# A change to a kernel

A Trainium2 kernel in raw Bass. Each change is traced through the code before it is run; then its result is given, and at the end why.

## The inputs

From the reference program:

~~~python
D_MODEL = 1024
BATCH = 1
SEQ = 1024
DEPTH = 1
ML_WIDTH = D_MODEL // 2
ML_HEADS = 4
ML_HEAD_DIM = ML_WIDTH // ML_HEADS
ML_CHUNK = 128
G_WIDTH = D_MODEL // 4
G_HEADS = 4
G_HEAD_DIM = G_WIDTH // G_HEADS
G_CHUNK = 128
C_WIDTH = D_MODEL // 4
C_GROUPS = 4
CONV_WIDTH = 31
MIX_WIDTH = ML_WIDTH + G_WIDTH + C_WIDTH
P_IN = 4 * ML_WIDTH + 2 * ML_HEADS + 2 * G_WIDTH + 2 * C_WIDTH
N_EXPERTS = 16
N_GROUPS = 4
EXPERTS_PER_GROUP = N_EXPERTS // N_GROUPS
TOP_K = 2
D_EXPERT = D_MODEL // 2
DEEPNORM_ALPHA = (2.0 * DEPTH) ** 0.25
DEEPNORM_BETA = (8.0 * DEPTH) ** -0.25
LN_EPS = 1e-5
kernel_name = "hybrid_mlstm_gmlp_conv_groupmoe_deepnorm"
~~~

The reference program's inputs, by name, type and shape:

~~~text
x: float32 [1, 1024, 1024]
w_in: float32 [1, 1024, 3080]
b_in: float32 [1, 3080]
mlstm_norm_w: float32 [1, 512]
gmlp_norm_w: float32 [1, 256]
gmlp_norm_b: float32 [1, 256]
gmlp_ws: float32 [1, 4, 128, 128]
gmlp_bs: float32 [1, 4, 128]
conv_w: float32 [1, 31, 256]
conv_b: float32 [1, 256]
conv_norm_w: float32 [1, 256]
conv_norm_b: float32 [1, 256]
w_out: float32 [1, 1024, 1024]
ln1_w: float32 [1, 1024]
ln1_b: float32 [1, 1024]
router_w: float32 [1024, 16]
router_b: float32 [16]
w_gate: float32 [1, 16, 1024, 512]
w_up: float32 [1, 16, 1024, 512]
w_down: float32 [1, 16, 512, 1024]
ln2_w: float32 [1, 1024]
ln2_b: float32 [1, 1024]
~~~

## The kernel

This version passes the check below. Parts that the changes do not touch are left out, as marked.

~~~python
from contextlib import ExitStack
import concourse.bass as bass
import numpy as np
from concourse import mybir
F32 = mybir.dt.float32
F32R = mybir.dt.float32r
I32 = mybir.dt.int32
BF16 = mybir.dt.bfloat16
ALU = mybir.AluOpType
AF = mybir.ActivationFunctionType
AX = mybir.AxisListType
P = 128
D = 1024
SEQ = 1024
KC = D // P
T = SEQ // P
# ... lines 17 to 23 left out
NE = 16
NG = 4
EG = NE // NG
DE = 512
FC = DE // P
ALPHA = 2.0 ** 0.25
LN_EPS = 1e-5
ML_EPS = 1e-6
# ... lines 32 to 38 stand in the diff
C_GV = C_GU + GW
C_CA = C_GV + GW
GROUPS = [(C_GATE, 2 * HEADS + GW), (C_GV, GW), (C_CA, 2 * CW), (C_Q, MLW), (C_K, MLW), (C_V, MLW), (C_O, MLW)]
JOBS = 8
# ... lines 43 to 48 stand in the diff
        self.c, self.n, self.r, self.b = c, n, r, n % 2
    def plus(self, d):
        n = self.n + d
        return Chunk(self.c + d, n, self.r + (n // 2 - self.n // 2))
def chunk_steps(eng, step, own=None):
# ... lines 54 to 78 left out
    def link(self, ins):
        self.eng.wait_ge(self.sem, self.done(ins))
# ... lines 81 to 85 left out
def hybrid_kernel(nc, x, w_in, b_in, mlstm_norm_w, gmlp_norm_w, gmlp_norm_b, gmlp_ws, gmlp_bs,
# ... lines 87 to 89 left out
    with ctx:
        def sb(name, shape, dt=F32):
            return ctx.enter_context(nc.sbuf_tensor(name, shape, dt))
        def sem(name):
            return ctx.enter_context(nc.semaphore(name))
# ... lines 95 to 97 left out
        out_tiles = out[0].rearrange("(t p) n -> t p n", p=P)
# ... lines 99 to 103 left out
        k_dram = dram("k_scratch", (SEQ, MLW))
        v_dram = dram("v_scratch", (SEQ, MLW))
        og_dram = dram("og_scratch", (SEQ, MLW))
        hb_dram = dram("hb_scratch", (SEQ, GW))
        q_dram = dram("q_scratch", (P, HEADS, SEQ))
        nm_dram = dram("nm_scratch", (T * HEADS, P))
        x1_dram = dram("x1_scratch", (P + SEQ, D))
        acc_dram = dram("sum_scratch", (P + SEQ, D))
        gate_dram = dram("gate_scratch", (P + SEQ, NE))
# ... lines 113 to 121 left out
        arena = sb("arena", [P, 12352 + 2048])
        stage = arena[:, 0:12288].rearrange("p (s n) -> p s n", s=UNITS)
# ... lines 124 to 130 left out
        def at(phase, *shape):
            n = int(np.prod(shape))
            o = used[phase]
            used[phase] = o + n
            assert used[phase] <= NF, (phase, used[phase])
            v = work[:, o:o + n]
            if len(shape) == 2:
                v = v.rearrange("p (a b) -> p a b", a=shape[0])
            elif len(shape) == 3:
                v = v.rearrange("p (a b c) -> p a b c", a=shape[0], b=shape[1])
            return v
        ident = sb("ident", [P, P])
        tri = sb("tri", [P, P])
        ones = sb("ones", [P, P])
        small = sb("small", [P, SMALL])
        small_used = [0]
        def sm(*shape):
            n = int(np.prod(shape))
            o = small_used[0]
            small_used[0] = o + n
            assert o + n <= SMALL, o + n
            v = small[:, o:o + n]
            if len(shape) == 2:
                v = v.rearrange("p (a b) -> p a b", a=shape[0])
            elif len(shape) == 3:
                v = v.rearrange("p (a b c) -> p a b c", a=shape[0], b=shape[1])
            return v
        NC_ = T * HEADS
        uS = sm(NC_)
        w4 = sm(4, NC_)
        logits = sm(T, NE)
        cols = sm(80)
# ... lines 163 to 166 left out
        slot = sm(2, T)
        st_a = sm(T, 6)
        mv_a = sm(T, 2)
        rs_a = sm(T)
        st_b = sm(HEADS, 6)
        mv_b = sm(HEADS, 2)
        rs_b = sm(HEADS)
        den = sm(HEADS)
# ... lines 175 to 182 stand in the diff
        i_desc = sm(NE)
        i_thr = sm(T - 1)
        i_tok = sm(1)
        tok1 = sb("tile_tokens", [P, 1], I32)[:, :]
        tok_gate = sb("tile_gates", [P, 1], I32)[:, :]
        tok_out = sb("tile_sums", [P, 1], I32)[:, :]
        parts = sb("slot_parts", [P, 2, 2, T], I32)
# ... lines 190 to 195 stand in the diff
        mlw = at("a", MLW)
        gnw = at("a", 2, GW)
        wsT = at("a", HEADS, P)
        ev = at("a", 4, 512)
# ... lines 200 to 239 left out
        ones_bf = whole[:, 2 * T * (P + 64) + T * NE:2 * T * (P + 64) + T * NE + P]
# ... lines 241 to 245 left out
        more_than = at("c", NE, T - 1)
        partf = at("c", 2, 2, T)
        hot_tile = at("c", 2 * T, 32)
        tok_sum = at("c", 64)
# ... lines 250 to 255 stand in the diff
        first_sum = at("c", 2)
        hot_first = hot_hi.rearrange("p i n -> p (i n)").rearrange("p (t n) -> p t n", n=P)
        used["d"] = 3072
        sil = at("d", DE)
        hid = at("d", DE)
        xe = at("d", D)
        ys = at("d", D)
        ln2 = at("d", 2, D)
        psum = ctx.enter_context(nc.psum_tensor("banks", [P, 8, 512], F32))
        def bank(i):
            return psum[:, i, :]
# ... lines 267 to 280 left out
        st_full = [sem(f"stage{i}_loaded") for i in range(UNITS)]
# ... lines 282 to 289 left out
        dve_own, act_own = sem("dve_own"), sem("act_own")
# ... lines 291 to 303 left out
        fin_std = sem("ln2_deviation")
# ... lines 305 to 319 left out
        xw_hi, xw_lo, xw_used = sem("expert_hi"), sem("expert_lo"), sem("expert_units_used")
        idx_ready, xe_in, xeT_ps, xe_hi, xe_lo = (
            sem(n) for n in ("tile_tokens_ready", "rows_gathered", "rows_transposed", "rows_hi", "rows_lo"))
# ... lines 323 to 326 left out
        gates_ready, gates_out, gate_idx_ready, gate_in, sum_index_ready, out_idx_ready, acc_done = (
            sem(n) for n in ("gates_ready", "gates_stored", "gate_tokens_ready", "gates_gathered", "sum_index_ready",
                             "tile_sums_ready", "sums_complete"))
        gate_ps, up_ps, sil_sb, hid_sb, hidT_ps, hr_hi, hr_lo, y_ps, y_sb, y_out = (
            sem(n) for n in ("gate_ready", "up_ready", "silu_ready", "hidden_ready", "hidden_transposed", "hidden_hi",
                             "hidden_lo", "down_ready", "down_copied", "down_stored"))
        fin_stats, bias_ready, fin_diag, fin_ps, out_ready, stored = (
            sem(n) for n in ("ln2_stats", "bias_parts_ready", "ln2_scales_ready", "result_summed", "result_ready", "stored"))
        block = ctx.enter_context(nc.Block())
        waits_passed = sem("waits_passed")
        def wait_apart(eng, signal, count):
            eng.wait_ge(signal, count)
            eng.sem_inc(waits_passed, 1)
# ... lines 340 to 348 left out
        BEFORE = [staged_count(n) // 16 for n in (32, 33, 34, 35, 20, 21, 22, 23)] + [2] * 4
        O_BANK = (2, 3, 4, 2, 3, 4, 6, 7)
        def unit_source(e, u):
            if u < 8:
                return (gate_v, up_v)[u // 4][bass.ds(e, 1), :, 2 * (u % 4):2 * (u % 4) + 2, :].rearrange("e p k n -> p (e k) n")
            a, f = divmod(u - 8, 2)
            return down_v[bass.ds(e, 1), :, a, f, :].rearrange("e p n -> p (e n)")
# ... lines 356 to 361 left out
        def wait_unit_used(eng, u, e, g):
            if u % 4 == 3:
                eng.wait_ge((gate_ps, up_ps, y_ps)[u // 4], (2 * g + 2) if u // 4 == 1 else (g + 1))
            else:
                eng.wait_ge(xw_used, e * 9 + (u // 4) * 3 + u % 4 + 1)
        def each_tile(eng, regs, body, own=None):
            g_reg, low, high = (eng.alloc_register(f"{regs}_{n}") for n in ("tile", "counts", "later_counts"))
            eng.reg_mov(g_reg, 0)
            for i, reg in enumerate((low, high)):
                eng.reg_mov(reg, eng.value_load(ntiles[0:1, i:i + 1], min_val=0, max_val=WORD))
            if own:
                own.settle()
            def one(e, last, more):
                if own:
                    own.settle()
                body(e, eng.snap(g_reg, min_val=0, max_val=TILES_MAX - 1), last, more)
                if own:
                    own.settle()
                eng.reg_add(g_reg, g_reg, 1)
            def expert(e, more):
                extra = eng.snap(eng.snap(low) & (T - 1), min_val=0, max_val=T - 1)
                eng.reg_mov(low, (eng.snap(low) >> 3) + ((eng.snap(high) & (T - 1)) << 21))
                eng.reg_mov(high, eng.snap(high) >> 3)
                with eng.If(extra > 0):
                    with eng.Fori(0, extra):
                        one(e, False, more)
                one(e, True, more)
            with eng.Fori(0, NE - 1) as i:
                expert(eng.snap(i, min_val=0, max_val=NE - 2), True)
            expert(NE - 1, False)
            if own:
                own.settle()
            return eng.snap(g_reg, min_val=NE, max_val=TILES_MAX)
        def load_unit(sp, e, u):
            sp.dma_start(unit_slot(u), unit_source(e, u)).then_inc(st_full[u], 16)
        def sp_experts(sp):
            sp.wait_ge(lg_ps, PRIMED + T)
            sp.wait_ge(x1_out, PRIMED + 32 * T)
            for u in range(8, UNITS):
                load_unit(sp, 0, u)
            sp.wait_ge(gates_ready, 1)
            sp.dma_start(gate_dram[P:P + SEQ, :].rearrange("(t p) e -> p t e", p=P), rt[:, 2]).then_inc(gates_out, 16)
            with sp.Fori(1, NE) as i:
                e = sp.snap(i, min_val=1, max_val=NE - 1)
                for u in range(UNITS):
                    sp.wait_ge(xw_lo, UNITS * (e - 1) + u + 1)
                    load_unit(sp, e, u)
            sp.wait_ge(xw_lo, UNITS * NE)
# ... lines 410 to 421 stand in the diff
        bias_sum = arena[0:3, 9728 + D:9728 + 2 * D]
        scales = [sil[:, i * P:(i + 1) * P] for i in range(2)]
        def pool_experts(pool, own):
            def gather(j):
                pool.wait_ge(xe_in, 16 * j)
                pool.tensor_copy(tok1, tok[:, bass.ds(j, 1)]).then_inc(idx_ready, 1)
                pool.wait_ge(xeT_ps, j)
                wait_apart(pool, idx_ready, j)
                pool.indirect_dma_start(out=xe, out_offset=None, in_=x1_dram,
                                        in_offset=bass.IndirectOffsetOnAxis(ap=tok1, axis=0)).then_inc(xe_in, 16)
            def gather_gates(j, first=False):
                if not first:
                    pool.wait_ge(gate_in, 16 * j)
                pool.tensor_copy(tok_gate, tok[:, bass.ds(j, 1)]).then_inc(gate_idx_ready, 1)
                wait_apart(pool, gate_idx_ready, j + 1)
                pool.indirect_dma_start(out=gate_rows, out_offset=None, in_=gate_dram,
                                        in_offset=bass.IndirectOffsetOnAxis(ap=tok_gate, axis=0)).then_inc(gate_in, 16)
            def add_rows(g):
                pool.wait_ge(y_out, ADDED + 16 * g)
                pool.tensor_copy(tok_out, tok_sums[:, bass.ds(g, 1)]).then_inc(out_idx_ready, 1)
                pool.wait_ge(y_sb, PRIMED + g + 1)
# ... lines 443 to 454 stand in the diff
            pool.indirect_dma_start(out=xe, out_offset=None, in_=x1_dram,
                                    in_offset=bass.IndirectOffsetOnAxis(ap=tok1, axis=0)).then_inc(xe_in, 16)
            pool.wait_ge(tok_ready, 1)
            gather(1)
            pool.wait_ge(gates_out, 16)
            gather_gates(0, True)
            for i, src in enumerate((ln2_w[0], ln2_b[0])):
                pool.dma_start(ln2[:, i, :], src.partition_broadcast(P)).then_inc(y_out, 16)
# ... lines 463 to 472 stand in the diff
            flat = disp.rearrange("p t e -> p (t e)")
            pe.matmul(bank(0)[:, 0:n], stri, flat, start=True, stop=False)
            for j in range(1, T):
                pe.matmul(bank(0)[:, j * NE:n], ones_bf, flat[:, 0:n - j * NE], start=False, stop=(j == T - 1))
            for t in range(T):
                last = pe.matmul(bank(1)[:, 0:NE], ones_bf, disp[:, t, :], start=(t == 0), stop=(t == T - 1))
# ... lines 479 to 483 left out
            def transpose_rows(j):
                pe.wait_ge(xe_in, j * 16 + 16)
                for k in range(KC):
                    last = pe.transpose(psum[:, 4 + k // 4, (k % 4) * P:(k % 4 + 1) * P], xe[:, k:D:KC], ident[:, :])
                last.then_inc(xeT_ps, 1)
            def transpose_hidden(g, a):
                pe.wait_ge(hid_sb, 2 * g + a + 1)
                for f in range(2):
                    last = pe.transpose(bank(hidT_bank[a])[:, f * P:(f + 1) * P], hid[:, a * DH2 + f:(a + 1) * DH2:2], ident[:, :])
                last.then_inc(hidT_ps, 1)
            def body(e, g, last_tile, more):
                pe.wait_ge(xe_lo, g + 1)
                for k in range(KC):
                    if k % 2 == 0:
                        pe.wait_ge(xw_lo, e * UNITS + k // 2 + 1)
                    for i, (hx, hw) in enumerate(PASSES):
                        last = pe.matmul(bank(0), XR[:, hx, k, :], wg[:, hw, k, :], start=(k == 0 and i == 0), stop=(k == KC - 1 and i == 2))
                    if last_tile and k % 2 == 1 and k < KC - 1:
                        last.then_inc(xw_used, 1)
                last.then_inc(gate_ps, 1)
                for a in range(2):
                    for k in range(KC):
                        if a == 0 and k % 2 == 0:
                            pe.wait_ge(xw_lo, e * UNITS + 4 + k // 2 + 1)
                        if a == 1 and k == KC // 2:
                            transpose_hidden(g, 0)
                        for i, (hx, hw) in enumerate(PASSES):
                            last = pe.matmul(bank(up_bank[a])[:, 0:DH2], XR[:, hx, k, :], wu[:, hw, k, a * DH2:(a + 1) * DH2],
                                             start=(k == 0 and i == 0), stop=(k == KC - 1 and i == 2))
# ... lines 513 to 519 stand in the diff
                    if f % 2 == 0:
                        pe.wait_ge(hr_lo, 2 * g + f // 2 + 1)
                    pe.wait_ge(xw_lo, e * UNITS + 8 + f + 1)
                    for i, (hx, hw) in enumerate(PASSES):
                        for half in range(2):
                            last = pe.matmul(bank(2 + half), HR[:, hx, f, :], wd[:, hw, f, half * 512:half * 512 + 512],
                                             start=(f == 0 and i == 0), stop=(f == FC - 1 and i == 2))
                    if last_tile and f < FC - 1:
                        last.then_inc(xw_used, 1)
                last.then_inc(y_ps, 1)
            pe.wait_ge(xe_in, 16)
            for k in range(KC):
                last = pe.transpose(psum[:, 4 + k // 4, (k % 4) * P:(k % 4 + 1) * P], xe[:, k:D:KC], ident[:, :])
                if k == KC // 2 - 1:
                    last.then_inc(first_T, 1)
            last.then_inc(xeT_ps, 1)
            pe.wait_ge(hot_ready, 1)
            for i in range(2 * T):
                last = pe.matmul(bank(2)[:, 0:64], hot_lo[:, i, :], hot_hi[:, i, :], start=(i == 0), stop=(i == 2 * T - 1))
            last.then_inc(tok_ps, 1)
            pe.wait_ge(ntiles_ready, 1)
# ... lines 541 to 554 stand in the diff
            if before:
                wait_unit_used(act, u, *before)
            act.activation(unit_split(u, 0), unit_slot(u), AF.Copy).then_inc(xw_hi, 1)
        def expert_lo(dve, e, u, count):
            dve.wait_ge(xw_hi, count)
            dve.tensor_tensor(unit_split(u, 1), unit_slot(u), unit_split(u, 0).bitcast(F32), ALU.subtract).then_inc(xw_lo, 1)
        def act_experts(act, own):
# ... lines 562 to 565 left out
            for u in range(4, UNITS):
                split_hi(0, u, None)
            def rows_hi(j):
                act.wait_ge(xeT_ps, j + 1)
                act.activation(XR[:, 0], psum[:, 4:6, :].rearrange("p a (k n) -> p (a k) n", n=P), AF.Copy).then_inc(xe_hi, 1)
            for half, transposed, signal in ((0, first_T, first_hi), (1, xeT_ps, xe_hi)):
                act.wait_ge(transposed, 1)
                act.activation(XR[:, 0, half * 4:half * 4 + 4, :], bank(4 + half).rearrange("p (k n) -> p k n", n=P), AF.Copy).then_inc(signal, 1)
            def hidden_hi(g, a):
                act.wait_ge(hidT_ps, 2 * g + a + 1)
                act.activation(HR[:, 0, 2 * a:2 * a + 2], bank(hidT_bank[a])[:, 0:DH2].rearrange("p (f n) -> p f n", f=2), AF.Copy).then_inc(hr_hi, 1)
            def body(e, g, last_tile, more):
                def split(*units):
                    if last_tile and more:
                        for u in units:
                            split_hi(e + 1, u, (e, g))
                act.wait_ge(gate_ps, g + 1)
                act.activation(sil, bank(0), AF.Silu).then_inc(sil_sb, 1)
                split(0, 1)
                hidden_hi(g, 0)
# ... lines 586 to 591 stand in the diff
                act.wait_ge(y_ps, g + 1)
                act.wait_ge(y_out, ADDED + g * 16)
                act.wait_ge(gate_in, g * 16 + 16)
                act.activation(ys, psum[:, 2:4, :].rearrange("p a n -> p (a n)"), AF.Copy,
                               scale=gate_rows[:, bass.ds(e, 1)]).then_inc(y_sb, 1)
# ... lines 597 to 611 stand in the diff
            def grp(v):
                return v.rearrange("p t (g e) -> p (t g) e", g=NG)
            def over(v, n):
                return v.unsqueeze(2).to_broadcast([P, T, n])
            dve.wait_ge(rt_exp, 1)
# ... lines 617 to 625 left out
            def first_max(dst, src, desc, n):
                own.link(dve.tensor_reduce(mx, src, AX.X, ALU.max))
                own.link(dve.tensor_tensor(dst, src, over(mx, n), ALU.is_equal))
                own.link(dve.tensor_tensor(dst, dst, desc.unsqueeze(1).to_broadcast([P, T, n]), ALU.mult))
                own.link(dve.tensor_reduce(mx, dst, AX.X, ALU.max))
                own.link(dve.tensor_tensor(dst, dst, over(mx, n), ALU.is_equal))
# ... lines 632 to 638 left out
            own.link(dve.tensor_scalar(gsel, gsel, 1.0, -NEG, ALU.subtract, ALU.mult))
# ... lines 640 to 650 left out
            dve.tensor_tensor(hot_first, i_lo.unsqueeze(1).to_broadcast([P, T, P]), over(first_key, P), ALU.is_equal).then_inc(first_hot_ready, 1)
# ... lines 652 to 654 left out
            dve.scalar_tensor_tensor(tok1, first_sum[:, 1:2], float(P), first_sum[:, 0:1], ALU.mult, ALU.add).then_inc(first_tok_ready, 1)
# ... lines 656 to 658 left out
            dve.scalar_tensor_tensor(rtv(2), rtv(2), 1.0 / ALPHA, over(mx, NE), ALU.mult, ALU.mult).then_inc(gates_ready, 1)
# ... lines 660 to 662 left out
            own.link(dve.tensor_scalar(cnt[:, 2, :], cnt[:, 1, :], 1.0, float(P), ALU.add, ALU.mult))
            own.link(dve.memset(cnt[:, 4, :], 0.0))
            own.link(dve.tensor_tensor_scan(cnt[:, 3, :], cnt[:, 2, :], cnt[:, 4, :], 0.0, ALU.add, ALU.add))
            own.link(dve.tensor_tensor(cnt[:, 4, :], cnt[:, 3, :], cnt[:, 2, :], ALU.subtract))
# ... lines 667 to 670 left out
            own.link(dve.tensor_scalar(parts[:, 0], sloti[:, :, :], P - 1, None, ALU.bitwise_and))
            own.link(dve.tensor_scalar(parts[:, 1], sloti[:, :, :], 7, None, ALU.logical_shift_right))
            own.link(dve.tensor_copy(partf, parts[:, :, :, :]))
            dve.tensor_tensor(hot_lo, i_lo.unsqueeze(1).to_broadcast([P, 2 * T, P]),
                              partf[:, 0].rearrange("p a t -> p (a t)").unsqueeze(2).to_broadcast([P, 2 * T, P]), ALU.is_equal)
            own.link(dve.tensor_tensor(hot_tile, i_lo[:, 0:32].unsqueeze(1).to_broadcast([P, 2 * T, 32]),
                                       partf[:, 1].rearrange("p a t -> p (a t)").unsqueeze(2).to_broadcast([P, 2 * T, 32]), ALU.is_equal))
# ... lines 678 to 685 left out
            for half, copied, signal in ((0, first_hi, first_lo), (1, xe_hi, xe_lo)):
                dve.wait_ge(copied, 1)
                dve.tensor_tensor(XR[:, 1, half * 4:half * 4 + 4, :], bank(4 + half).rearrange("p (k n) -> p k n", n=P),
                                  XR[:, 0, half * 4:half * 4 + 4, :].bitcast(F32), ALU.subtract).then_inc(signal, 1)
            dve.wait_ge(tok_ps, 1)
            own.link(dve.tensor_copy(tok_sum, bank(2)[:, 0:64]))
# ... lines 692 to 698 stand in the diff
                dve.wait_ge(xe_hi, j + 1)
                dve.tensor_tensor(XR[:, 1], psum[:, 4:6, :].rearrange("p a (k n) -> p (a k) n", n=P), XR[:, 0].bitcast(F32),
                                  ALU.subtract).then_inc(xe_lo, 1)
            for u in range(4, UNITS):
                split_lo(0, u)
            dve.wait_ge(ntiles_ready, 1)
            def hidden(g, a):
                half = slice(a * DH2, (a + 1) * DH2)
                dve.wait_ge(up_ps, 2 * g + a + 1)
                dve.wait_ge(sil_sb, g + 1)
                dve.tensor_tensor(hid[:, half], sil[:, half], bank(up_bank[a])[:, 0:DH2], ALU.mult).then_inc(hid_sb, 1)
            def hidden_lo(g, a):
# ... lines 711 to 721 stand in the diff
                hidden(g, 1)
# ... lines 723 to 755 stand in the diff
                sp.dma_start(stage[:, t, :], x_tiles[t]).then_inc(st_full[t], 16)
            load_x_tile(0)
            n = 0
            for c0, width in GROUPS:
                for u in range(4):
# ... lines 761 to 764 left out
                    sp.dma_start(staged_unit(n)[:, 0:2 * width].rearrange("p (k n) -> p k n", k=2),
                                 win_v[:, 2 * u:2 * u + 2, c0:c0 + width]).then_inc(st_full[staged_slot(n)], 16)
# ... lines 767 to 770 left out
            def load_wout(ks):
                for k in ks:
                    sp.dma_start(stage[:, WOUT_SLOT[k], :], wout_v[k]).then_inc(st_full[WOUT_SLOT[k]], 16)
# ... lines 774 to 776 left out
            for rows_out in (x1_dram, acc_dram):
# ... lines 778 to 780 left out
            def load_kqv(ch):
                c, b = ch.c, ch.b
                rng = bass.ds(c * P, P)
# ... lines 784 to 786 left out
            def load_nm(ch):
                sp.dma_start(nm[ch.b], nm_dram[bass.ds(ch.c * HEADS, HEADS), :].partition_broadcast(P)).then_inc(nm_in[ch.b], 16)
            def load_og_hb(ch):
                b, rng = ch.b, bass.ds(ch.c * P, P)
                sp.dma_start(hbin[b], hb_dram[rng, :]).then_inc(og_hb_in[b], 16)
                sp.dma_start(og[b], og_dram[rng, :].rearrange("p (h n) -> p h n", h=HEADS)).then_inc(og_hb_in[b], 16)
            def load_x(ch):
                sp.dma_start(xin[ch.b], x[0][bass.ds(ch.c * P, P), :]).then_inc(x_in[ch.b], 16)
            def store_x1(ch):
                sp.wait_ge(x1_ready, ch.c + 1)
                for rows_out in (x1_dram, acc_dram):
                    sp.dma_start(rows_out[bass.ds(P + ch.c * P, P), :], x1s).then_inc(x1_out, 16)
# ... lines 799 to 847 left out
        def _(pool):
            own = Links(pool, sem("pool_own"), "pool_links")
            for s in (lg_read, x1_out, x1T_ps, lg_ps, y_sb):
                pool.sem_inc(s, PRIMED)
            pool.memset(ones[:, :], 1.0)
            own.link(pool.memset(ident[:, :], 0.0))
            pool.affine_select(out=ident[:, :], in_=ident[:, :], compare_op=ALU.not_equal, fill=1.0, base=0,
# ... lines 855 to 857 left out
            for i in range(NE // 2):
                pool.memset(place[:, i:i + 1], float(T ** i))
# ... lines 860 to 873 left out
            def weigh_v(ch):
# ... lines 875 to 878 left out
                pool.tensor_tensor(vw, vau[b], w4[:, 0, bass.ds(ch.c * HEADS, HEADS)].unsqueeze(2).to_broadcast([P, HEADS, DH + 1]),
# ... lines 880 to 922 left out
        def _(pe):
            pe.wait_ge(made, 2)
            def transpose_x(t):
                pe.wait_ge(st_full[t], 16)
# ... lines 927 to 929 left out
                for k in range(KC):
                    last = pe.transpose(psum[:, b + k // 4, (k % 4) * P:(k % 4 + 1) * P], stage[:, t, k:D:KC], ident[:, :])
                last.then_inc(xt_ready, 1)
            def group(g, width, features, turn=0, first=False, jobs=range(JOBS)):
                for j in jobs:
# ... lines 935 to 937 left out
                    for k in range(KC):
                        if j == 0 and k % 2 == 0:
                            pe.wait_ge(w_lo, g * 4 + k // 2 + 1)
                        for i, (hx, hw) in enumerate(PASSES):
                            if features:
                                f, half = (j // 2 + turn) % 4, j % 2
                                last = pe.matmul(b, wc[:, hw, k, f * P:(f + 1) * P], xT[:, hx, k, half * 512:half * 512 + 512],
# ... lines 945 to 958 left out
            for h in range(HEADS):
                pe.transpose(bank(4)[:, h * P:(h + 1) * P], wsl[:, h, :], ident[:, :])
            pe.wait_ge(small_in, 16 * SMALL_LOADS)
            pe.transpose(bank(5)[:, 0:80], packed, ident[0:80, 0:80]).then_inc(ws_ready, 1)
# ... lines 963 to 968 left out
            pe.transpose(bank(5)[0:NC_, 128:256], uS, ident[:, :])
            pe.transpose(bank(5)[0:NC_, 256:384], gt[:, 6, :], ident[:, :]).then_inc(g_uT, 1)
            group(3, GROUPS[3][1], True)
            pe.wait_ge(g_cm, 1)
            pe.transpose(bank(5)[:, 384:384 + NC_], gT[0:NC_, 0, :], ident[0:NC_, 0:NC_])
            pe.transpose(bank(5)[0:1, 448:448 + NC_], gT[0:NC_, 1, 0:1], ident[0:NC_, 0:NC_]).then_inc(g_back, 1)
# ... lines 975 to 1001 left out
            pe.transpose(bank(5)[0:NC_, 0:P], gt[:, 0, :], ident[:, :]).then_inc(g_nmT, 1)
            def channel_sums(src, signal):
                for half in range(2):
                    for f in range(2):
                        last = pe.matmul(bank(6 + half), ones[:, :], src[:, f, half * 512:half * 512 + 512], start=(f == 0), stop=(f == 1))
# ... lines 1007 to 1011 left out
            def transpose_k(ch):
# ... lines 1013 to 1015 left out
                for h in range(HEADS):
                    last = pe.transpose(bank(0)[:, h * P:(h + 1) * P], kin[ch.b][:, h, :], ident[:, :])
# ... lines 1018 to 1024 left out
            def numerators(ch):
# ... lines 1026 to 1034 left out
                for h in range(HEADS):
                    o = (h % 2) * (DH + 1)
                    pe.matmul(psum[:, 4 + h // 2, o:o + DH + 1], qin[b][:, h, :], C[:, h, :], start=True, stop=True)
                for h in range(HEADS):
                    o = (h % 2) * (DH + 1)
                    last = pe.matmul(psum[:, 2 + h // 2, o:o + DH + 1], nm[b][:, h, :], vau[b][:, h, :], start=True, stop=True)
                last.then_inc(ii_ps, 1)
            def state_products(ch):
                pe.wait_ge(vw_sb, ch.c + 1)
                pe.wait_ge(inter_sb, ch.c + 1)
                for h in range(HEADS):
                    o = (h % 2) * (DH + 1)
                    last = pe.matmul(psum[:, 4 + h // 2, o:o + DH + 1], kin[ch.b][:, h, :], vw[:, h, :], start=True, stop=True)
                last.then_inc(state_ps, 1)
            def out_projection(ch, half, ks):
                if half == 0:
                    pe.wait_ge(xr_lo, ch.c + 1)
                if ch.n == 0 and ks[0] == 0:
                    pe.wait_ge(proj_read, 7 * JOBS - 1 + half)
                if ks[0] == 0 and ch.n >= 1:
                    pe.wait_ge(y_summed, 2 * ch.c - 1 + half)
                for k in ks:
                    if ch.n == 0 and half == 0:
                        pe.wait_ge(w_lo, 28 + k + 1)
                    for i, (hx, hw) in enumerate(PASSES):
                        last = pe.matmul(bank(6 + half), XRb[ch.b][:, hx, k, :], wo[:, hw, k, half * 512:half * 512 + 512],
# ... lines 1061 to 1063 left out
            def transpose_x1(ch):
# ... lines 1065 to 1074 left out
                for k in range(KC):
# ... lines 1076 to 1078 left out
                    last = pe.transpose(psum[:, 2 + k // 4, (k % 4) * P:(k % 4 + 1) * P], x1s[:, k * P:(k + 1) * P], ident[:, :])
# ... lines 1080 to 1090 left out
            def transpose_h(ch):
# ... lines 1092 to 1096 left out
                for h in range(HEADS):
                    pe.transpose(bank(0)[:, h * P:(h + 1) * P], ha[:, h, :], ident[:, :])
                for k in range(2):
                    last = pe.transpose(bank(1)[:, k * P:(k + 1) * P], hbin[ch.b][:, k * P:(k + 1) * P], ident[:, :])
# ... lines 1101 to 1149 left out
        def _(act):
            own = Links(act, act_own, "act_links")
            def x_hi(t):
                act.wait_ge(xt_ready, t + 1)
                b = 4 + 2 * (t % 2)
                act.activation(xT[:, 0, :, t * P:(t + 1) * P], psum[:, b:b + 2, :].rearrange("p a (k n) -> p (a k) n", n=P),
                               AF.Copy).then_inc(xt_hi, 1)
            def split_hi(g, u):
                n, width = 4 * g + u, GROUPS[g][1]
                act.wait_ge(st_full[staged_slot(n)], staged_count(n))
# ... lines 1160 to 1163 left out
                act.activation(wc[:, 0, 2 * u:2 * u + 2, 0:width],
                               staged_unit(n)[:, 0:2 * width].rearrange("p (k n) -> p k n", k=2), AF.Copy).then_inc(w_hi, 1)
# ... lines 1166 to 1170 left out
            for g in range(2):
# ... lines 1172 to 1179 left out
                if g == 0:
                    own.link(act.activation(gt[:, 0, :].rearrange("p (t h) -> p t h", t=T), gates[:, :, HEADS:2 * HEADS], AF.Abs))
                    own.link(act.activation(gt[:, 0, :], gt[:, 0, :], AF.Exp, scale=-1.0))
                    act.activation(gt[:, 1, :], gt[:, 0, :], AF.Ln, bias=1.0).then_inc(g_ln, 1)
# ... lines 1184 to 1188 left out
            own.link(act.activation(rs_a, mv_a[:, :, 1], AF.Ln, bias=LN_EPS))
# ... lines 1190 to 1202 left out
            act.activation(gT[0:NC_, 2, :], bank(5)[0:NC_, 0:P], AF.Copy).then_inc(g_nm, 1)
            def copy_kT(ch):
                act.wait_ge(kT_ps, ch.c + 1)
                act.activation(kT, bank(0).rearrange("p (h n) -> p h n", h=HEADS), AF.Copy).then_inc(kT_sb, 1)
# ... lines 1207 to 1215 left out
            own.link(act.activation(cv[:, 0, :], psum[:, 6:8, :].rearrange("p a n -> p (a n)"), AF.Ln, scale=1.0 / CW, bias=LN_EPS))
            act.activation(cv[:, 0, :], cv[:, 0, :], AF.Exp, scale=-0.5).then_inc(cv_rstd, 1)
            def split_wout(ks):
                for k in ks:
                    s = WOUT_SLOT[k]
                    act.wait_ge(st_full[s], 16 * BEFORE[s])
# ... lines 1222 to 1225 left out
                    act.activation(wo[:, 0, k, :], stage[:, s, :], AF.Copy).then_inc(w_hi, 1)
            def decays(ch):
                act.wait_ge(nm_masked, ch.c + 1)
                for h in range(HEADS):
                    v = nm[ch.b][:, h, :]
                    last = act.activation(v, v, AF.Exp, bias=uS[:, bass.ds(ch.c * HEADS + h, 1)])
                last.then_inc(e_sb, 1)
            def scale_inter(ch):
# ... lines 1234 to 1236 left out
                for h in range(HEADS):
                    o = (h % 2) * (DH + 1)
                    last = act.activation(num[:, h, :], psum[:, 4 + h // 2, o:o + DH + 1], AF.Copy,
                                          scale=w4[:, 2, bass.ds(ch.c * HEADS + h, 1)])
                last.then_inc(inter_sb, 1)
            def deviation(dst, var, eps, stats, count, signal):
                act.wait_ge(stats, count)
                act.activation(dst, var, AF.Sqrt, bias=eps).then_inc(signal, 1)
            def copy_x1T(ch):
                if ch.n == T - 1:
                    act.wait_ge(x1T_half_ps, 1)
                    act.wait_ge(lg_ps, PRIMED + ch.c)
                    act.activation(x1T[:, 0:512], bank(2), AF.Copy).then_inc(x1T_half, 1)
                    act.wait_ge(x1T_ps, PRIMED + ch.c + 1)
                    act.activation(x1T[:, 512:D], bank(3), AF.Copy).then_inc(x1T_sb, 1)
# ... lines 1252 to 1254 left out
                act.activation(x1T, psum[:, 2:4, :].rearrange("p a n -> p (a n)"), AF.Copy).then_inc(x1T_sb, 1)
            def split_h(ch):
# ... lines 1257 to 1260 left out
                act.activation(hi[:, 0:4, :], bank(0).rearrange("p (h n) -> p h n", h=HEADS), AF.Copy)
                act.activation(hi[:, 4:6, :], bank(1)[:, 0:256].rearrange("p (h n) -> p h n", h=2), AF.Copy)
                act.activation(hi[:, 6:8, :], acc[:, :, bass.ds(ch.c * P, P)], AF.Copy).then_inc(xr_hi, 1)
            def step(ch):
# ... lines 1265 to 1271 left out
                if n >= 2:
                    deviation(rs_c, mv_c[:, 1:2], LN_EPS, r_stats, ch.c - 1, r_std)
# ... lines 1274 to 1298 left out
            for f in range(2):
                last = act.activation(acc[:, f, :], acc[:, f, :], AF.Silu, scale=convc[:, 1, f:f + 1], bias=convc[:, 2, f:f + 1])
# ... lines 1301 to 1308 left out
        def _(dve):
            own = Links(dve, dve_own, "dve_links")
            own.link(dve.memset(gT[:, 2, :], 0.0))
            def x_lo(t):
                dve.wait_ge(xt_hi, t + 1)
                b = 4 + 2 * (t % 2)
                dve.tensor_tensor(xT[:, 1, :, t * P:(t + 1) * P], psum[:, b:b + 2, :].rearrange("p a (k n) -> p (a k) n", n=P),
                                  xT[:, 0, :, t * P:(t + 1) * P].bitcast(F32), ALU.subtract).then_inc(xt_lo, 1)
            def split_lo(g, u):
                n, width = 4 * g + u, GROUPS[g][1]
                dve.wait_ge(w_hi, n + 1)
                dve.tensor_tensor(wc[:, 1, 2 * u:2 * u + 2, 0:width],
                                  staged_unit(n)[:, 0:2 * width].rearrange("p (k n) -> p k n", k=2),
                                  wc[:, 0, 2 * u:2 * u + 2, 0:width].bitcast(F32), ALU.subtract).then_inc(w_lo, 1)
# ... lines 1323 to 1332 left out
            for g in range(2):
                for t in range(T):
# ... lines 1335 to 1348 left out
                    if g == 1 and t == 3:
                        dve.wait_ge(g_ln, 1)
                        dve.scalar_tensor_tensor(tab(2), f_pre, 0.0, tab(1), ALU.min, ALU.subtract).then_inc(g_logf, 1)
# ... lines 1352 to 1356 left out
            def gv_statistics():
                for t in range(T):
                    dve.wait_ge(act_done, T + t + 1)
                    own.link(dve.bn_stats(st_a[:, t, :], gvs[:, t, :]))
                    last = dve.bn_aggr(mv_a[:, t, :], st_a[:, t, :])
                last.then_inc(gv_stats, 1)
            def gate_sums():
# ... lines 1364 to 1366 left out
                own.link(dve.tensor_tensor(uS.rearrange("p (t h) -> p t h", t=T), i_pre, tab(3), ALU.subtract))
                dve.tensor_tensor(gt[:, 6, :], gt[:, 4, :], uS, ALU.add).then_inc(g_u, 1)
            for j in range(JOBS):
# ... lines 1370 to 1373 left out
                f, half = (j // 2 + 2) % 4, j % 2
                dve.wait_ge(proj_done, n + 1)
                if f >= 2:
                    dve.tensor_scalar(acc[:, f - 2, half * 512:half * 512 + 512], bank(j % 4), bq_fm[:, 4 + f:5 + f], None,
                                      ALU.add).then_inc(proj_read, 1)
                else:
                    dve.wait_ge(act_done, 2 * T + 4)
                    dve.scalar_tensor_tensor(cpad[:, f, TAPS - 1 + half * 512:TAPS - 1 + half * 512 + 512], bank(j % 4),
                                             bq_fm[:, 4 + f:5 + f], acc[:, f, half * 512:half * 512 + 512],
# ... lines 1383 to 1387 left out
            def tap(i):
                for f in range(2):
                    if i == 0:
                        last = dve.tensor_scalar(acc[:, f, :], cpad[:, f, 0:SEQ], convw[:, f, 0:1], convc[:, 0, f:f + 1], ALU.mult, ALU.add)
# ... lines 1392 to 1437 left out
            def split_wout(ks):
                for k in ks:
                    dve.wait_ge(w_hi, 28 + k + 1)
                    dve.tensor_tensor(wo[:, 1, k, :], stage[:, WOUT_SLOT[k], :], wo[:, 0, k, :].bitcast(F32), ALU.subtract).then_inc(w_lo, 1)
# ... lines 1442 to 1485 left out
            for g in range(3, 7):
                for j in range(JOBS):
# ... lines 1488 to 1501 left out
                    for _ in range(2 if j % 2 else 1):
                        if taps < TAPS:
# ... lines 1504 to 1506 left out
                            if taps == TAPS:
                                dve.wait_ge(dve_own, tapped)
                                dve.sem_inc(taps_done, 1)
# ... lines 1510 to 1548 left out
            def residual1(ch, half):
                v = xin[ch.b][:, half * 512:half * 512 + 512]
                dve.wait_ge(x_in[ch.b], 16 * ch.r + 16)
                dve.wait_ge(y_half, 2 * ch.c + half + 1)
                dve.scalar_tensor_tensor(v, v, ALPHA, bank(6 + half), ALU.mult, ALU.add).then_inc(y_summed, 1)
            def half_statistics1(ch, half):
                dve.wait_ge(y_summed, 2 * ch.c + half + 1)
                return dve.bn_stats(st_c[:, half, :], xin[ch.b][:, half * 512:half * 512 + 512])
            def statistics1(ch):
                wait_apart(dve, dve_own, own.done(half_statistics1(ch, 1)))
                dve.bn_aggr(mv_c, st_c).then_inc(r_stats, 1)
# ... lines 1560 to 1564 left out
            def scale1(ch):
# ... lines 1566 to 1572 left out
                else:
                    for half, signal in ((slice(0, 512), x1_half), (slice(512, D), x1_ready)):
                        dve.scalar_tensor_tensor(x1s[:, half], v[:, half], rs_c, ln1[:, 1, half], ALU.mult, ALU.add).then_inc(signal, 1)
            def read_logits(ch):
                dve.wait_ge(lg_ps, PRIMED + ch.c + 1)
                dve.tensor_copy(logits[:, bass.ds(ch.c, 1), :], bank(2)[:, 0:NE].unsqueeze(1)).then_inc(lg_read, 1)
# ... lines 1579 to 1645 left out
~~~

## The check

Each version is built for the chip and then run in the instruction-level simulator with its race detector on. The run must end, and the outputs must be finite and agree with the reference within bounds. A version can fail by a data race, a semaphore race, a deadlock, NaN or inf, wrong values, a read of memory that it has not written, or a refusal by the build. The simulator fills memory that was never written with NaN and refuses most reads of bytes that still belong to an earlier tile. The race detector takes semaphore waits and drains, with what follows from them, as order. Queue order serves between TensorE's matmuls and transposes, except in the row-tile case below; on another engine it does not order a compute instruction's write after an earlier compute instruction's read, whatever the distance. It also counts as data races, when nothing orders them, two engines on one PSUM bank and 32-partition quadrant, reads included; two matmuls from different row tiles of one tiling mode into one bank and quadrant; and two Pool instructions in which different Q7 cores both read or both write the same 16 partitions, the cores being counted from each operand's start partition. A wait on an engine's compute instruction covers its earlier compute instructions. Most reads of SBUF or PSUM bytes last written under another tensor's name are refused, padding included.

## Change 1, to the kernel above

~~~diff
--- before.py
+++ after.py
@@ -32,7 +32,7 @@
 KSCALE = DH ** -0.5
 NEG = -1.0e30
 TILES_MAX = (2 * SEQ + NE * (P - 1)) // P
-SMALL = 1160
+SMALL = 1163
 UNITS = 12
 C_Q, C_K, C_V, C_O, C_GATE = 0, MLW, 2 * MLW, 3 * MLW, 4 * MLW
 C_GU = C_GATE + 2 * HEADS
@@ -43,6 +43,8 @@
 DH2 = DE // 2
 PASSES = ((0, 0), (1, 0), (0, 1))
 PRIMED = 1
+LAST_ROWS = 4
+NOWHERE = 8192
 ADDED = 32
 class Chunk:
     def __init__(self, c, n, r):
@@ -175,8 +177,8 @@
         st_c = sm(2, 6)
         mv_c = sm(2)
         rs_c = sm(1)
-        mv_f = sm(T, 2)
-        rs_f = sm(T)
+        mv_f = sm(T + 1, 2)
+        rs_f = sm(T + 1)
         gate_rows = sm(NE)
         rb = sm(NE)
         i_lo = sm(P)
@@ -190,6 +192,7 @@
         sloti = sb("slot_index", [P, 2, T], I32)
         tok = sb("token_index", [P, 33], I32)
         tok_sums = sb("sum_index", [P, 32], I32)
+        tok_rows = parts[:, :, :, :].rearrange("p a b t -> p (a b t)")
         ntiles = sb("extra_tiles", [1, 3], I32)
         place = sm(NE // 2)
         b_tm = at("a", 5, 512)
@@ -250,6 +253,7 @@
         packing = at("c", 2, NE // 2)[0:1]
         packed_sum = at("c", 2)[0:1]
         unused = at("c", 32)
+        nowhere = at("c", 32)
         first_ids = at("c", T).bitcast(BF16).rearrange("p (t i) -> p t i", i=2)
         others = at("c", T)
         first_key = at("c", T)
@@ -410,12 +414,17 @@
             sp.wait_ge(acc_done, 1)
             for t in range(T):
                 sp.dma_start(final(t), acc_dram[P + t * P:P + (t + 1) * P, :]).then_inc(st_full[t], 16)
-            for t in range(T):
-                sp.wait_ge(out_ready, t + 1)
-                sp.dma_start(out_tiles[t], final(t)).then_inc(stored, 16)
+            for i in range(T + 1):
+                if i != LAST_ROWS:
+                    sp.wait_ge(out_ready, i + 1)
+                    sp.dma_start(out_tiles[token_tile(i)], result_rows(i)).then_inc(stored, 16)
             sp.wait_ge(stored, 16 * T)
         def final(t):
             return arena[:, t * D:(t + 1) * D]
+        def token_tile(i):
+            return i - (i > LAST_ROWS)
+        def result_rows(i):
+            return ys if i == LAST_ROWS else final(token_tile(i))
         bias_rows = whole[0:3, 0:D]
         bias_part = [arena[0:3, 8192 + i * 512:8192 + (i + 1) * 512].bitcast(BF16) for i in range(3)]
         bias_rest = arena[0:3, 9728:9728 + D]
@@ -443,12 +452,22 @@
                 wait_apart(pool, out_idx_ready, g + 1)
                 pool.indirect_dma_start(out=acc_dram, out_offset=bass.IndirectOffsetOnAxis(ap=tok_out, axis=0), in_=ys,
                                         in_offset=None, compute_op=ALU.add).then_inc(y_out, 16)
+            def gather_sums(g):
+                wait_apart(pool, y_out, ADDED + 16 * g)
+                pool.sem_inc(acc_done, 1)
+                pool.tensor_copy(tok_out, tok_sums[:, bass.ds(g, 1)]).then_inc(out_idx_ready, 1)
+                wait_apart(pool, xe_in, 16 * g + 32)
+                wait_apart(pool, out_idx_ready, g + 1)
+                pool.indirect_dma_start(out=xe, out_offset=None, in_=acc_dram,
+                                        in_offset=bass.IndirectOffsetOnAxis(ap=tok_out, axis=0)).then_inc(xe_in, 16)
+                pool.tensor_copy(tok1, tok_rows[:, bass.ds(g, 1)]).then_inc(idx_ready, 1)
             def body(e, g, last, more):
                 if more or not last:
                     gather(g + 2)
-                add_rows(g)
-                if more or not last:
+                    add_rows(g)
                     gather_gates(g + 1)
+                else:
+                    gather_sums(g)
             pool.wait_ge(x1_out, PRIMED + 32 * T)
             pool.wait_ge(rows_filled, 48)
             pool.wait_ge(first_tok_ready, 1)
@@ -463,10 +482,12 @@
             pool.wait_ge(sum_index_ready, 1)
             pool.wait_ge(ntiles_ready, 1)
             total = each_tile(pool, "pool", body)
-            pool.wait_ge(xe_in, total * 16 + 16)
-            wait_apart(pool, xeT_ps, total + 1)
+            pool.wait_ge(out_ready, LAST_ROWS + 1)
+            pool.wait_ge(stored, 16 * T)
+            wait_apart(pool, idx_ready, total + 1)
+            pool.indirect_dma_start(out=out[0], out_offset=bass.IndirectOffsetOnAxis(ap=tok1, axis=0), in_=ys, in_offset=None,
+                                    bounds_check=SEQ - 1, oob_is_err=False).then_inc(y_out, 16)
             wait_apart(pool, y_out, ADDED + total * 16)
-            pool.sem_inc(acc_done, 1)
         def pe_experts(pe):
             pe.wait_ge(dispatch_ready, 1)
             n = T * NE
@@ -513,7 +534,8 @@
                         if a == 1 and last_tile and k % 2 == 1 and k < KC - 1:
                             last.then_inc(xw_used, 1)
                     last.then_inc(up_ps, 1)
-                transpose_rows(g + 1)
+                if more or not last_tile:
+                    transpose_rows(g + 1)
                 transpose_hidden(g, 1)
                 pe.wait_ge(y_sb, PRIMED + g)
                 for f in range(FC):
@@ -541,14 +563,15 @@
             pe.wait_ge(xw_lo, 4)
             each_tile(pe, "pe", body)
             pe.wait_ge(bias_ready, 1)
-            for t in range(T):
-                if t >= 3:
-                    pe.wait_ge(out_ready, t - 2)
+            for i in range(T + 1):
+                b = (4, 6, 0)[i % 3]
+                if i >= 3:
+                    pe.wait_ge(out_ready, i - 2)
                 for half in range(2):
-                    pe.matmul(bank(2 * (t % 3) + half), ones_bf[0:3, :], bias_rows[:, half * 512:half * 512 + 512], start=True, stop=False)
-                pe.wait_ge(fin_diag, t + 1)
+                    pe.matmul(bank(b + half), ones_bf[0:3, :], bias_rows[:, half * 512:half * 512 + 512], start=True, stop=False)
+                pe.wait_ge(fin_diag, i + 1)
                 for half in range(2):
-                    last = pe.matmul(bank(2 * (t % 3) + half), scales[t % 2], final(t)[:, half * 512:half * 512 + 512], start=False, stop=True)
+                    last = pe.matmul(bank(b + half), scales[i % 2], result_rows(i)[:, half * 512:half * 512 + 512], start=False, stop=True)
                 last.then_inc(fin_ps, 1)
         def expert_hi(act, e, u, before):
             act.wait_ge(st_full[u], (e + (BEFORE[u] + 1)) * 16)
@@ -586,6 +609,8 @@
                 split(2)
                 hidden_hi(g, 1)
                 split(3)
+                if last_tile and not more:
+                    return
                 act.wait_ge(up_ps, 2 * g + 2)
                 rows_hi(g + 1)
                 split(4, 5, 6, 7)
@@ -597,15 +622,16 @@
                 split(8, 9, 10, 11)
             act.wait_ge(ntiles_ready, 1)
             each_tile(act, "act", body, own)
-            def result(t):
-                act.wait_ge(fin_ps, t + 1)
-                act.activation(final(t), psum[:, 2 * (t % 3):2 * (t % 3) + 2, :].rearrange("p a n -> p (a n)"), AF.Copy).then_inc(out_ready, 1)
-            for t in range(T):
-                act.wait_ge(fin_stats, t + 1)
-                act.activation(rs_f[:, t:t + 1], mv_f[:, t, 1:2], AF.Sqrt, bias=LN_EPS / ALPHA ** 2).then_inc(fin_std, 1)
-                if t > 0:
-                    result(t - 1)
-            result(T - 1)
+            def result(i):
+                b = (4, 6, 0)[i % 3]
+                act.wait_ge(fin_ps, i + 1)
+                act.activation(result_rows(i), psum[:, b:b + 2, :].rearrange("p a n -> p (a n)"), AF.Copy).then_inc(out_ready, 1)
+            for i in range(T + 1):
+                act.wait_ge(fin_stats, i + 1)
+                act.activation(rs_f[:, i:i + 1], mv_f[:, i, 1:2], AF.Sqrt, bias=LN_EPS / ALPHA ** 2).then_inc(fin_std, 1)
+                if i > 0:
+                    result(i - 1)
+            result(T)
         def dve_experts(dve, own):
             def rtv(i):
                 return rt[:, i]
@@ -692,7 +718,9 @@
             dve.scalar_tensor_tensor(tok[:, 0:32], tok_sum[:, 32:64], float(P), tok_sum[:, 0:32], ALU.mult, ALU.add).then_inc(tok_ready, 1)
             dve.wait_ge(tok_ready, 1)
             own.link(dve.tensor_scalar(unused, tok[:, 0:32], 0.0, i_tok, ALU.is_equal, ALU.mult))
-            dve.tensor_tensor(tok_sums[:, :], tok[:, 0:32], unused, ALU.add).then_inc(sum_index_ready, 1)
+            dve.tensor_tensor(tok_sums[:, :], tok[:, 0:32], unused, ALU.add)
+            own.link(dve.tensor_scalar(nowhere, tok[:, 0:32], 0.0, float(NOWHERE), ALU.is_equal, ALU.mult))
+            dve.scalar_tensor_tensor(tok_rows[:, :], tok[:, 0:32], -float(P), nowhere, ALU.add, ALU.add).then_inc(sum_index_ready, 1)
             def split_lo(e, u):
                 expert_lo(dve, e, u, e * UNITS + u + 1)
             def rows_lo(j):
@@ -711,11 +739,24 @@
                 dve.wait_ge(hr_hi, 2 * g + a + 1)
                 dve.tensor_tensor(HR[:, 1, 2 * a:2 * a + 2], bank(hidT_bank[a])[:, 0:DH2].rearrange("p (f n) -> p f n", f=2),
                                   HR[:, 0, 2 * a:2 * a + 2].bitcast(F32), ALU.subtract).then_inc(hr_lo, 1)
+            def split_bias():
+                dve.wait_ge(y_out, ADDED)
+                b, b_rest = ln2[0:3, 1, :], bias_rest
+                own.link(dve.tensor_copy(bias_part[0], b))
+                own.link(dve.tensor_tensor(b_rest, b, bias_part[0], ALU.subtract))
+                own.link(dve.tensor_copy(bias_part[1], b_rest))
+                own.link(dve.tensor_tensor(b_rest, b_rest, bias_part[1], ALU.subtract))
+                own.link(dve.tensor_copy(bias_part[2], b_rest))
+                own.link(dve.tensor_scalar(bias_sum, bias_part[0], ident[0:3, 0:1], None, ALU.mult))
+                own.link(dve.scalar_tensor_tensor(bias_sum, bias_part[1], ident[0:3, 1:2], bias_sum, ALU.mult, ALU.add))
+                dve.scalar_tensor_tensor(bias_rows, bias_part[2], ident[0:3, 2:3], bias_sum, ALU.mult, ALU.add).then_inc(bias_ready, 1)
             def body(e, g, last_tile, more):
                 def split(*units):
                     if last_tile and more:
                         for u in units:
                             split_lo(e + 1, u)
+                if last_tile and not more:
+                    split_bias()
                 hidden(g, 0)
                 split(0)
                 hidden_lo(g, 0)
@@ -723,33 +764,34 @@
                 split(1)
                 hidden_lo(g, 1)
                 split(2, 3)
-                rows_lo(g + 1)
+                if more or not last_tile:
+                    rows_lo(g + 1)
                 split(4, 5, 6, 7, 8, 9, 10, 11)
-            each_tile(dve, "dve", body, own)
-            dve.wait_ge(y_out, ADDED)
-            b, b_rest = ln2[0:3, 1, :], bias_rest
-            own.link(dve.tensor_copy(bias_part[0], b))
-            own.link(dve.tensor_tensor(b_rest, b, bias_part[0], ALU.subtract))
-            own.link(dve.tensor_copy(bias_part[1], b_rest))
-            own.link(dve.tensor_tensor(b_rest, b_rest, bias_part[1], ALU.subtract))
-            own.link(dve.tensor_copy(bias_part[2], b_rest))
-            own.link(dve.tensor_scalar(bias_sum, bias_part[0], ident[0:3, 0:1], None, ALU.mult))
-            own.link(dve.scalar_tensor_tensor(bias_sum, bias_part[1], ident[0:3, 1:2], bias_sum, ALU.mult, ALU.add))
-            dve.scalar_tensor_tensor(bias_rows, bias_part[2], ident[0:3, 2:3], bias_sum, ALU.mult, ALU.add).then_inc(bias_ready, 1)
-            for t in range(T):
-                dve.wait_ge(st_full[t], 16 * (BEFORE[t] + NE + 1))
-                for i in range(2):
-                    last = dve.bn_stats(st_c[:, i, :], final(t)[:, i * 512:(i + 1) * 512])
+            total = each_tile(dve, "dve", body, own)
+            for i in range(T + 1):
+                v = result_rows(i)
+                if i == LAST_ROWS:
+                    dve.wait_ge(acc_done, 1)
+                    wait_apart(dve, gate_in, total * 16)
+                    wait_apart(dve, xe_in, total * 16 + 32)
+                    wait_apart(dve, y_ps, total)
+                    own.link(dve.scalar_tensor_tensor(v, psum[:, 2:4, :].rearrange("p a n -> p (a n)"), gate_rows[:, NE - 1:NE], xe,
+                                                      ALU.mult, ALU.add))
+                else:
+                    t = token_tile(i)
+                    dve.wait_ge(st_full[t], 16 * (BEFORE[t] + NE + 1))
+                for half in range(2):
+                    last = dve.bn_stats(st_c[:, half, :], v[:, half * 512:(half + 1) * 512])
                 wait_apart(dve, dve_own, own.done(last))
-                dve.bn_aggr(mv_f[:, t, :], st_c).then_inc(fin_stats, 1)
-                dve.wait_ge(fin_stats, t + 1)
-                own.link(dve.scalar_tensor_tensor(final(t), final(t), mv_f[:, t, 0:1], ln2[:, 0, :], ALU.subtract, ALU.mult))
-                r = rs_f[:, t:t + 1]
-                dve.wait_ge(fin_std, t + 1)
+                dve.bn_aggr(mv_f[:, i, :], st_c).then_inc(fin_stats, 1)
+                dve.wait_ge(fin_stats, i + 1)
+                own.link(dve.scalar_tensor_tensor(v, v, mv_f[:, i, 0:1], ln2[:, 0, :], ALU.subtract, ALU.mult))
+                r = rs_f[:, i:i + 1]
+                dve.wait_ge(fin_std, i + 1)
                 own.link(dve.reciprocal(r, r))
-                if t >= 2:
-                    dve.wait_ge(fin_ps, t - 1)
-                dve.tensor_scalar(scales[t % 2], ident[:, :], r, None, ALU.mult).then_inc(fin_diag, 1)
+                if i >= 2:
+                    dve.wait_ge(fin_ps, i - 1)
+                dve.tensor_scalar(scales[i % 2], ident[:, :], r, None, ALU.mult).then_inc(fin_diag, 1)
         @block.sync
         def _(sp):
             def load_x_tile(t):
~~~

### Trace

1. Hunks in order.
 - SMALL goes 1160 to 1163; `LAST_ROWS = 4` and `NOWHERE = 8192` are added.
 - `mv_f` and `rs_f` grow to T+1 rows.
 - `tok_rows` is an int32 view of `parts`; `nowhere` takes 32 columns of phase "c".
 - SP stores eight of nine results, skipping i=4, whose rows live in `ys`.
 - Pool: the last tile runs `gather_sums` instead of `add_rows`, and a bounds-checked scatter of `ys` into `out` ends the engine's work.
 - PE: no `transpose_rows` on the last tile; final banks become (4, 6, 0).
 - ACT: returns early on the last tile; nine results.
 - DVE: builds `tok_rows`; `split_bias` moves into the last tile's body; `rows_lo` is skipped there; the final loop has nine trips, with i=4 reading banks 2 and 3.

2. Space and indices. `mv_f` grows by 2 and `rs_f` by 1, matching 1163. `parts` has 2·2·8 = 32 columns, so `tok_rows[:, ds(g,1)]` fits g ≤ 31. Old `parts` was read by `own.link(dve.tensor_copy(partf, ...))`, which is waited on before the new write. A padding token 0 gives 0 − 128 + 8192 = 8064, above SEQ−1, and is dropped through `oob_is_err=False`; a real token 128..1151 gives 0..1023. Other "c" buffers are partly left out, so that sum cannot be formed.

3. Pool counts, last g = total−1. `add_rows` ran total−1 times, so `y_out` is 32 + 16(total−1), exactly `ADDED + 16 * g`. Gathers 0..total give `xe_in` = 16(total+1) = 16g+32. The extra gather j=total waits `xeT_ps` ≥ total; PE makes one initial and total−1 later transposes, so that is met. `gather_sums` brings `xe_in` to 16(total+2), the value DVE awaits. `out_idx_ready` reaches g+1. `idx_ready` has total from `gather` plus one: total+1, as awaited. Could `tok1` be overwritten under the gather reading it? `wait_apart(pool, xe_in, 16 * g + 32)` precedes the copy.

4. Early `acc_done`. SP then loads `final(t)` into arena 0:8192. It has already waited `xw_lo, UNITS * NE`, so every staged unit has been read by ACT and DVE. All adds into `acc_dram` have landed by the `y_out` wait, and `gather_sums` only reads it.

5. i=4 on DVE. It awaits `acc_done` (so `ys` is no longer read by an add), `gate_in` 16·total (first plus total−1 gathers), `xe_in`, and `y_ps` total. One input is in PSUM and one in SBUF, legal by the Trainium skill's PSUM page. The expert is NE−1, matching column `NE - 1:NE`. The result is the other tiles' sum plus gate times y, as the removed add gave.

6. Banks. i=0 uses 4 and 5, last read by the row splits before `xe_lo`, on which PE waits. i=1 and i=2 use 6, 7, 0, 1; `up_bank` and `hidT_bank` are left out, but PE passed `hid_sb` and `hr_lo` 2g+2, which cover hidden and transposed reads, and the SiLU read through `sil_sb`. Banks 2 and 3 are left to DVE. Trip 3 returns to bank 4 after `out_ready` 1; trip 8 uses bank 0 after `out_ready` 6.

7. Stores. Pool waits `out_ready` 5 and `stored` 128 before scattering, so the stale rows SP wrote are replaced in order. The last `y_out` value is ADDED + 16·total: total−1 adds and one scatter.

8. `split_bias`. It now opens the last body, before `hidden(g, 0)`. Its first instruction is `own.link(dve.tensor_copy(bias_part[0], b))`, writing arena 8192 to 8703 on partitions 0 to 2. `stage` covers arena 0:12288 in 12 slots of 1024, so slot 8 starts at 8192. The body of `unit_slot` is left out, but units, `st_full[u]` and `final(t)` all follow slot numbering, so unit 8 is taken as those bytes. Who read them last? DVE itself: `split_lo(15, 8)` at the end of expert 14's last body, reading `unit_slot(u)`.

9. Does anything order that read before the write? With no extra tile for expert 15, DVE issues split_lo(15, 8), (15, 9), (15, 10), (15, 11), then settles, register work, `dve.wait_ge(y_out, ADDED)`, and the copy.
 - The `y_out` value comes from the two ln2 loads, unconnected with DVE.
 - The `xw_hi` waits for units 9 to 11 lead to ACT, whose `wait_unit_used` leads to PE on expert 14, which awaited only expert 14's `xw_lo` and DVE's `hr_lo` 2g+2, issued before split_lo(15, 8).
 - `hidden` and `hidden_lo` of the last tile, whose `hr_hi` wait would cover it, come after.
 - Queue order does not order a write after an earlier read on DVE.

10. Does `own.settle()` close it? Its body is left out. `split_lo` increments `xw_lo`, not `dve_own`, and the bodies hold no link before this change, so a settle dealing in link counts would not wait for it. No printed line makes it a drain.

11. With an extra tile the answer differs. The earlier tile's `hid_sb` increment comes after split_lo(15, 8); PE waits on it, ACT's `hr_hi` follows, and DVE waits `hr_hi`, which covers the read. So the race depends on expert 15 having at most 128 rows, about an even matter with 2048 assignments over 16 experts. In the old place, after `each_tile`, the last tile itself gave this cover.

12. Later writes of `split_bias`: `bias_rest` at 9728 and `bias_sum` at 10752 overlap units 9 to 11, but the first link waits on an instruction after all those reads. `bias_rows` lies on `hot_lo` bytes, released by `tok_ps`.

13. ACT's early return drops waits on `up_ps`, `y_ps`, `y_out` and `gate_in`; the first serves the skipped `rows_hi`, and the others move to DVE or Pool as in step 5. `scales` overwrite `sil` after links that cover `hidden`.

14. Weighing. Counts, banks and the scatter all close. One place remains open in the printed lines: the write of `bias_part[0]` over unit 8 after DVE's own unwaited read, certain when expert 15 has a single tile and settle is not a drain. A data race is the likelier forecast, with a pass close behind.

Verdict before the run: it fails with a data race (chance of passing: 46 in 100).

### Result

The version failed with a data race.

~~~text
RaceCondition: Single-core race (core 0)
WRITE(arena) without proper synchronization with prior op READ(arena) which is DVE instruction #912, but this WRITE is only synchronized with DVE instructions through #904.
Prior Instruction I-6511 : DVE TensorTensor wait:S[expert_hi]>=R[DVE_tmp_6508] out=[dt.float32r@split_weights_set+12288:[[24576, 128], [1, 1024]]] in=[dt.float32@arena_set+8192:[[14400, 128], [1, 1024]], dt.float32@split_weights_set+8192:[[24576, 128], [1, 1024]]] op=AluOpType.subtract  update:S[expert_lo]++1
Current Instruction I-6596 : DVE TensorCopy wait:S[down_stored]>=32 out=[dt.bfloat16@arena_set+16384:[[28800, 3], [1, 1024]]] in=[dt.float32@work_set+7168:[[9130, 3], [1, 1024]]]  update:S[dve_own]++1
~~~

## Trying a fix

Steps 8 to 10 found it. I-6511 is `split_lo(15, 8)`, DVE #912; I-6596 is the `bias_part[0]` copy, synchronized only through #904. Its bf16 offset 16384 is fp32 column 8192. The repair must cover that read; `xw_lo` at `UNITS * NE` counts it and its followers.

~~~diff
--- before.py
+++ after.py
@@ -741,4 +741,5 @@
                                   HR[:, 0, 2 * a:2 * a + 2].bitcast(F32), ALU.subtract).then_inc(hr_lo, 1)
             def split_bias():
+                dve.wait_ge(xw_lo, UNITS * NE)
                 dve.wait_ge(y_out, ADDED)
                 b, b_rest = ln2[0:3, 1, :], bias_rest
~~~

All 16 times 12 low splits are issued before expert 15's last tile, and that tile issues none, so the wait counts exactly 192 increments and cannot deadlock. It orders every DVE read of units 8 to 11 before the bias writes; ACT's reads are already behind the `xw_hi` waits. The main risk is a second fault hidden by the first, in the left-out bytes of `whole`, the unprinted banks or the nine-trip tail. The printed counts close, so a pass is likelier. Chance of passing: 80 in 100.

The patched version passed the check.

The run confirms that the wait removes the reported race and that no second fault shows in this check; the patched version was not run on a chip. It cures the fault: all 192 low splits are DVE's own and come before the last tile. It keeps the whole change and adds only order between DVE's own low splits and what follows them on DVE. Calling `split_bias` after `hidden_lo(g, 0)` is another place.

## Why change 1 failed

The check's stated rule decides: DVE queue order does not order a write after an earlier read. In the old place, after `each_tile`, the last tile's `hr_hi` waits covered the reads of the staged units.

Whether a chip would be harmed is unclear: three Vector splits stand between, and the Trainium skill's VectorE page measured one intervening operation removing a stale read-after-write; the pair here is a write after a read, so that measurement does not settle it.

The trace in hindsight. The forecast was right for the right cause; steps 8 and 9 decided it. Two wordings in step 9 are false. It says PE "awaited only expert 14's `xw_lo` and DVE's `hr_lo` 2g+2"; PE also waits on `xe_lo`, `hid_sb`, `xe_in` and `y_sb`. It also calls the `y_out` value unconnected with DVE, yet Pool waits on DVE's `tok_ready` before it issues the ln2 loads. The DVE increments awaited in both places still precede the read, so the finding stands.

Step 8's slot layout and step 10's doubt about `own.settle()` rested on left-out lines; the message confirms the bytes and shows that settling gave no order. The failure fits step 11's case without an extra tile. Step 12's placing of `bias_rows` on `hot_lo` bytes stays a guess, though the patched version passed.

To carry over. When a block that writes into reused memory is moved ahead of other work, list which waits it now precedes and see that every earlier read of those bytes is still ordered before the write. That includes the same engine's own reads, since under this check queue order on an engine other than TensorE does not order a compute instruction's write after an earlier compute instruction's read.
